# A change to a kernel

A Trainium2 kernel in raw Bass. Each change is traced through the code before it is run; then its result is given, and at the end why.

## The inputs

From the reference program:

~~~python
D_MODEL = 1024
BATCH = 1
SEQ = 512
DEPTH = 1
DEC_BATCH = 1
DEC_SEQ = 256
PAST_LEN = 128
A_HEADS = 4
A_HD = 64
A_VD = 2 * A_HD
A_ROT = A_HD // 4
A_THETA = 500000.0
Q_BLOCK = 128
R_HEADS = 4
R_DK = 64
R_DV = 2 * R_DK
R_CHUNK = 128
R_THETA = 10000.0
N_GROUPS = 4
EXPERTS_PER_GROUP = 8
N_EXPERTS = N_GROUPS * EXPERTS_PER_GROUP
TOP_K = 2
D_EXPERT = 512
EXPERT_BLOCK = 256
EPS = 1e-6
A_QK_W = A_HEADS * 2 * A_HD
A_V_W = A_HEADS * A_VD
R_QK_W = R_HEADS * R_DK
R_V_W = R_HEADS * R_DV
IN_WIDTHS = (A_QK_W, A_QK_W, A_V_W, R_QK_W, R_QK_W, R_V_W, R_V_W, D_MODEL, D_MODEL)
D_IN = sum(IN_WIDTHS)
kernel_name = 'hybrid_diffattn_retention_hmoe'
_drawn_inputs = setup_inputs
def setup_inputs(seed: int = 0) -> dict:
    key = jax.random.key(seed)
    ks = jax.random.split(key, 24)
    f32 = jnp.float32
    def nrm(k, shape, scale):
        return jax.random.normal(k, shape, f32) * scale
    base_decay = jnp.log(-jnp.log1p(-(2.0 ** (-5.0 - jnp.arange(R_HEADS, dtype=f32)))))
    return {
        'x_prompt': nrm(ks[0], (BATCH, SEQ, D_MODEL), 1.0),
        'x_sample': nrm(ks[1], (DEC_BATCH, DEC_SEQ, D_MODEL), 1.0),
        'attn_norm_g': 1.0 + nrm(ks[2], (DEPTH, D_MODEL), 0.02),
        'w_in': nrm(ks[3], (DEPTH, D_MODEL, D_IN), D_MODEL ** -0.5),
        'lam_q1': nrm(ks[4], (DEPTH, A_HD), 0.1),
        'lam_k1': nrm(ks[5], (DEPTH, A_HD), 0.1),
        'lam_q2': nrm(ks[6], (DEPTH, A_HD), 0.1),
        'lam_k2': nrm(ks[7], (DEPTH, A_HD), 0.1),
        'subln_g': 1.0 + nrm(ks[8], (DEPTH, A_VD), 0.02),
        'ret_decay_f': base_decay[None, :] + nrm(ks[9], (DEPTH, R_HEADS), 0.05),
        'ret_decay_b': base_decay[None, :] + nrm(ks[10], (DEPTH, R_HEADS), 0.05),
        'w_pa': nrm(ks[11], (DEPTH, A_V_W, D_MODEL), A_V_W ** -0.5),
        'w_pb': nrm(ks[12], (DEPTH, R_V_W, D_MODEL), R_V_W ** -0.5),
        'w_out': nrm(ks[13], (DEPTH, D_MODEL, D_MODEL), D_MODEL ** -0.5),
        'ffn_norm_g': 1.0 + nrm(ks[14], (DEPTH, D_MODEL), 0.02),
        'w_rg': nrm(ks[15], (DEPTH, D_MODEL, N_GROUPS), D_MODEL ** -0.5),
        'b_rg': nrm(ks[16], (DEPTH, N_GROUPS), 0.01),
        'w_re': nrm(ks[17], (DEPTH, N_GROUPS, D_MODEL, EXPERTS_PER_GROUP), D_MODEL ** -0.5),
        'b_re': nrm(ks[18], (DEPTH, N_GROUPS, EXPERTS_PER_GROUP), 0.01),
        'w1': nrm(ks[19], (DEPTH, N_EXPERTS, D_MODEL, D_EXPERT), D_MODEL ** -0.5),
        'w3': nrm(ks[20], (DEPTH, N_EXPERTS, D_MODEL, D_EXPERT), D_MODEL ** -0.5),
        'w2': nrm(ks[21], (DEPTH, N_EXPERTS, D_EXPERT, D_MODEL), D_EXPERT ** -0.5),
        'final_norm_g': 1.0 + nrm(ks[22], (D_MODEL,), 0.02),
    }
def setup_inputs(seed=0):
    import zlib
    import numpy as np
    out = dict(_drawn_inputs(seed))
    spreads = {}
    factors = {'subln_g': 2.948,
     'b_rg': 15.713,
     'b_re': 7.74,
     'final_norm_g': 22.544,
     'ffn_norm_g': 2.703}
    for name, (base, spread) in spreads.items():
        noise = np.random.default_rng([zlib.crc32(name.encode()), seed]).standard_normal(out[name].shape)
        drawn = base * np.exp(spread * noise) if base else spread * noise
        out[name] = jnp.asarray(drawn.astype(out[name].dtype))
    for name, factor in factors.items():
        out[name] = (out[name] * factor).astype(out[name].dtype)
    return out
~~~

## The kernel

This version passes the check below. Parts that the changes do not touch are left out, as marked.

~~~python
from contextlib import ExitStack
import concourse.bass as bass
from concourse import mybir
F32 = mybir.dt.float32
F32R = mybir.dt.float32r
I32 = mybir.dt.int32
U32 = mybir.dt.uint32
ALU = mybir.AluOpType
ACT = mybir.ActivationFunctionType
AX = mybir.AxisListType
P = 128
D = 1024
KC = D // P
SEQS = (512, 256)
T = sum(SEQS)
NT = T // P
H = 4
HD = 64
VD = 128
# ... lines 20 to 22 left out
NG, EPG = 4, 8
NE = NG * EPG
# ... lines 25 to 32 left out
KB = 1024
RELW = 7 * P
PIECE = 2048
RAWS = 6
HLS = 4
# ... lines 38 to 43 stand in the diff
                  ("cosR", 128), ("sinR", 128), ("e128", NE), ("grank", NG), ("erank", NE),
                  ("iota", P), ("thr", MAXB - 1), ("quart", 3), ("tok", NT)):
    _c[_name] = (_n, _n + _w)
    _n += _w
NCST = _n
def constants():
# ... lines 50 to 55 left out
    put("ident", np.eye(P))
# ... lines 57 to 75 left out
def hybrid_layer(nc, A):
    ctx = ExitStack()
    base = (nc.sbuf_base + 63) // 64 * 64
    RAW_O, HL_O, D_O, E_O = 0, 48 * KB, 112 * KB, 160 * KB
    def at(name, off, shape, dt=F32):
        return nc.alloc_sbuf_tensor_at(name, shape, dt, offset=base + off)
    raw = [at(f"raw{s}", RAW_O + s * 8 * KB, [P, PIECE]) for s in range(RAWS)]
    whi = [at(f"whi{s}", HL_O + s * 8 * KB, [P, PIECE], F32R) for s in range(HLS)]
    wlo = [at(f"wlo{s}", HL_O + (HLS + s) * 8 * KB, [P, PIECE], F32R) for s in range(HLS)]
    xTh = at("xTh", D_O, [P, KC, T], F32R)
    xTl = at("xTl", D_O + 24 * KB, [P, KC, T], F32R)
    oTh = [at(f"oTh{b}", D_O + b * 12 * KB, [P, H, T], F32R) for b in range(2)]
    oTl = [at(f"oTl{b}", D_O + (2 + b) * 12 * KB, [P, H, T], F32R) for b in range(2)]
# ... lines 89 to 104 left out
    rstd = small("rstd", [P, 32])
    rs_a = small("rs_a", [P, 32])
    gsub = small("gsub", [P, 1])
    lamv = small("lamv", [P, 4])
    decay = small("decay", [P, 8])
    mx = small("mx", [P, 2, 2])
# ... lines 111 to 123 left out
    F_O = off[0]
    FREE = 212800 - F_O
    assert FREE >= 36 * KB + 2400, FREE
    xin = at("xin", F_O, [P, NT, D])
    zst = [at(f"zst{s}", F_O + 24 * KB + s * 2 * KB, [P, 512]) for s in range(4)]
    junk = at("junk", F_O + 32 * KB, [P, D])
    rt_sq = at("rt_sq", F_O + 24 * KB, [P, D])
    zrow = at("zrow", F_O + 36 * KB, [P, 256])
    lamr = at("lamr", F_O + 36 * KB, [P, 4, HD])
    rt_v = at("rt_v", F_O + 32 * KB, [P, 4, 128])
    rt_p = at("rt_p", F_O + 36 * KB, [P, 4, 128])
    zqk = [at("zqk0", F_O, [P, 4, 1024]), at("zqk1", RAW_O, [P, 2, 1024])]
    zr = [at("zr0", F_O + 16 * KB, [P, 4, 512]), at("zr1", RAW_O + 8 * KB, [P, 2, 512])]
    zv = [at("zv0", HL_O + 24 * KB, [P, 4, 512]), at("zv1", RAW_O + 12 * KB, [P, 2, 512])]
    zvr = [at("zvr0", HL_O + 32 * KB, [P, 4, 512]), at("zvr1", RAW_O + 16 * KB, [P, 2, 512])]
    zgr = [at("zgr0", HL_O + 40 * KB, [P, 4, 512]), at("zgr1", RAW_O + 20 * KB, [P, 2, 512])]
    silu = [at("silu0", HL_O + 48 * KB, [P, 4, 512]), at("silu1", HL_O + 56 * KB, [P, 2, 512])]
    sqj = at("sqj", HL_O + 60 * KB, [P, 4, VD])
    qkT = at("qkT", HL_O, [P, 2, H, 512])
    rqkT = at("rqkT", HL_O + 16 * KB, [P, 2, 2, 512])
    wdec = at("wdec", RAW_O + 32 * KB, [P, H, RELW])
    prob = [at(f"prob{s}", F_O + s * 4 * KB, [P, 2, 512]) for s in range(2)]
# ... lines 146 to 153 stand in the diff
    xres = at("xres", F_O + 24 * KB, [P, D])
    g2 = at("g2", D_O + 40 * KB, [P, D])
    rT = at("rT", D_O + 44 * KB, [P, KC, P])
    rrow = [at(f"rrow{s}", F_O + (28 + 4 * s) * KB, [P, D]) for s in range(2)]
    wrt = at("wrt", F_O + 36 * KB, [P, KC, NG + NE])
    brt = at("brt", F_O + 36 * KB + 1280, [P, NG + NE])
    lg = at("lg", F_O + 36 * KB + 1536, [P, NT, NG + NE])
# ... lines 161 to 183 left out
    ehi = whi + [at(f"whi{s}", F_O + s % 4 * 8 * KB, [P, PIECE], F32R) for s in (4, 5)]
    elo = wlo + [at(f"wlo{s}", F_O + (2 + s % 4) * 8 * KB, [P, PIECE], F32R) for s in (4, 5)]
    ya = [[at(f"ya{t}{k}", RAW_O + (2 * t + k) * 4 * KB, [P, D]) for k in range(2)] for t in range(NT)]
# ... lines 187 to 189 left out
    ps = [ctx.enter_context(nc.psum_tensor(f"ps{i}", [P, 512], F32)) for i in range(8)]
# ... lines 191 to 193 left out
    ident = C("ident")
    z_d = nc.dram_tensor("z_scratch", [T, D_IN], F32, kind="Internal").ap()
    xn_d = nc.dram_tensor("xn_scratch", [T, D], F32, kind="Internal").ap()
    y_d = nc.dram_tensor("y_scratch", [NB * CAP, D], F32, kind="Internal").ap()
    def sem(name):
        return ctx.enter_context(nc.semaphore(name))
    with ctx:
# ... lines 201 to 204 left out
        s_raw = [sem(f"s_raw{s}") for s in range(RAWS)]
        s_hi = sem("s_hi")
        s_lo = sem("s_lo")
# ... lines 208 to 232 left out
        s_silu = sem("s_silu")
        s_rstd2 = sem("s_rstd2")
        s_ony = sem("s_ony")
# ... lines 236 to 241 stand in the diff
        s_aT = sem("s_aT")
        s_aTc = sem("s_aTc")
        s_o = sem("s_o")
        s_oc = sem("s_oc")
        s_rs = sem("s_rs")
        s_rm = sem("s_rm")
        s_ry = sem("s_ry")
        s_ryc = sem("s_ryc")
        s_on = sem("s_on")
        s_oT = sem("s_oT")
        s_oTh = sem("s_oTh")
        s_oTl = sem("s_oTl")
        s_gl = [sem(f"s_gl{s}") for s in range(2)]
        s_gs = sem("s_gs")
# ... lines 256 to 309 left out
        w_pab = [A[n][0].rearrange("(h p) n -> p h n", p=P) for n in ("w_pa", "w_pb")]
        e_w = {"w1": A["w1"][0].rearrange("e (p c) f -> e p (c f)", c=KC),
               "w3": A["w3"][0].rearrange("e (p c) f -> e p (c f)", c=KC),
# ... lines 313 to 318 stand in the diff
            else:
                eng.wait_ge(s_lo, 5 * b + (PRE + j + (j == 0)))
        SEQ_T0 = (0, 4)
        SEQ_NT = (4, 2)
        ITS = [(s, h, qt) for s in range(2) for h in range(H) for qt in range(SEQ_NT[s])]
        def rotary(eng, link, v, half, cs, sn, tmp):
# ... lines 325 to 332 left out
            eng.tensor_tensor(x1, r[0], r[1], ALU.subtract)
            link(eng.tensor_tensor(x2_, r[2], r[3], ALU.add))
        @block.sync
        def _(sp):
# ... lines 337 to 340 left out
            sp.dma_start(gsub[:, :], A["subln_g"][0].rearrange("(p c) -> p c", c=1)).then_inc(s_par, 16)
# ... lines 342 to 347 left out
            def z_piece(i, j):
                c = bass.ds(i * 1024 + (j // 2) * 512, 512)
                sp.dma_start(raw[j][:, :].rearrange("p (c n) -> p c n", n=512),
# ... lines 351 to 353 left out
            def z_pieces(i):
                for j in range(4):
                    sp.wait_ge(s_lo, 4 * i + (j - 3))
# ... lines 357 to 359 left out
            def z_rows(s, dst, c0, n, done):
                t0, nt = SEQ_T0[s], SEQ_NT[s]
                rows = z_d[t0 * P:(t0 + nt) * P, :].rearrange("(t p) n -> p t n", p=P)
                sp.dma_start(dst[s][:, :, :], rows[:, :, c0:c0 + n]).then_inc(done[s], 16)
# ... lines 364 to 372 left out
            sp.wait_ge(s_lo, ZP)
# ... lines 374 to 378 left out
            def p_piece(p):
                slot = (3 + p) % RAWS
                dst = raw[slot][:, :].rearrange("p (c n) -> p c n", n=512)
                if p < 4:
                    src = w_pab[p % 2][:, :, (p // 2) * 512:(p // 2) * 512 + 512]
                else:
# ... lines 385 to 415 stand in the diff
            sp.dma_start(wrt[:, :, 0:NG], A["w_rg"][0].rearrange("(p c) g -> p c g", c=KC)).then_inc(s_rp, 16)
            for g in range(NG):
                sp.dma_start(wrt[:, :, NG + g * EPG:NG + (g + 1) * EPG],
# ... lines 419 to 428 left out
            def e_pieces(b, e):
                for j in range(6):
                    if not isinstance(b, int):
                        rest_done(sp, b - 1, j)
                    src = e_w[("w1", "w3", "w2")[j // 2]][bass.ds(e, 1), :, (j % 2) * PIECE:(j % 2 + 1) * PIECE]
                    sp.dma_start(raw[j][:, :], src[0]).then_inc(s_raw[j], 16)
            sp.wait_ge(s_lo, PRE)
# ... lines 436 to 451 left out
        def _(pe):
# ... lines 453 to 456 left out
            def input_columns(t):
                pe.wait_ge(s_xs, t + 1)
                for j in range(2):
# ... lines 460 to 462 left out
                    for c in range(4):
                        mm = pe.transpose(ps[4 + n % 4][:, c * P:(c + 1) * P],
                                          xin[:, t, 4 * j + c::KC], ident)
                    mm.then_inc(s_nT, 1)
# ... lines 467 to 469 left out
            def z_chunk(i, m):
                for t in range(NT):
# ... lines 472 to 480 left out
                    for j in range(2):
                        s = 2 * m + j
                        if t == 0:
                            pe.wait_ge(s_lo, 4 * i + (s + 1))
                        for k in range(4):
                            c = 4 * j + k
                            mm = split_mm(bank[:, :], xTh[:, c, t * P:(t + 1) * P], xTl[:, c, t * P:(t + 1) * P],
                                          whi[s][:, k * 512:(k + 1) * 512], wlo[s][:, k * 512:(k + 1) * 512],
                                          c == 0, c == KC - 1)
                        if t == NT - 1 and j == 0:
                            mm.then_inc(s_pe, 1)
                    mm.then_inc(s_zmm, 1)
# ... lines 493 to 497 left out
            def to_columns(s):
                for g in range(12):
# ... lines 500 to 502 left out
                    if g >= 2:
                        pe.wait_ge(s_qTc, G - 1)
                    for t in range(SEQ_NT[s]):
# ... lines 506 to 521 stand in the diff
                i1 = i0 + H * nt
                def scores(n):
                    _, h, qt = ITS[n]
                    if n >= 2:
# ... lines 526 to 533 stand in the diff
                    rows = slice((h % 2) * HD, (h % 2 + 1) * HD)
                    if n >= 1:
                        pe.wait_ge(s_rm, n)
                    pe.matmul(ps[6][:, 0:S], rqkT[rows, 1, h // 2, kt * P:(kt + 1) * P],
                              rqkT[rows, 0, h // 2, 0:S], start=True, stop=True).then_inc(s_rs, 1)
                def values(n):
                    _, h, qt = ITS[n]
                    pe.wait_ge(s_aTc, n + 1)
                    if n >= 1:
                        pe.wait_ge(s_oc, n)
                    for kt in range(nt):
                        mm = pe.matmul(ps[5][:, (n % 4) * VD:(n % 4 + 1) * VD],
                                       attT[n % 2][:, kt * P:(kt + 1) * P],
                                       zv[s][:, kt, h * VD:(h + 1) * VD], start=(kt == 0), stop=(kt == nt - 1))
                    mm.then_inc(s_o, 1)
                def ret_values(n):
                    _, h, kt = ITS[n]
                    pe.wait_ge(s_rm, n + 1)
                    if kt == 0 and 4 * s + h >= 1:
                        pe.wait_ge(s_ryc, 4 * s + h)
                    for qt in range(nt):
                        mm = pe.matmul(ps[7][:, qt * VD:(qt + 1) * VD], smk[n % 2][:, qt * P:(qt + 1) * P],
                                       zvr[s][:, kt, h * VD:(h + 1) * VD], start=(kt == 0 and qt == 0),
                                       stop=(kt == nt - 1 and qt == nt - 1), skip_group_check=True)
                    mm.then_inc(s_ry, 1)
# ... lines 559 to 561 left out
                scores(i0)
                for n in range(i0, i1):
# ... lines 564 to 566 left out
                    if n == i0:
                        pe.wait_ge(s_zlv[s], 16 * 3)
                    if n > i0:
                        values(n - 1)
                        ret_values(n - 1)
                    pe.wait_ge(s_a, n + 1)
                    if n >= 1:
                        pe.wait_ge(s_aTc, n)
# ... lines 575 to 580 stand in the diff
            attend(0, 0)
# ... lines 582 to 609 stand in the diff
                for j in range(2):
                    n = 2 * t + j
                    if n >= 2:
                        pe.wait_ge(s_mTl, n - 1)
                    for c in range(4):
                        mm = pe.transpose(ps[4 + n % 2][:, c * P:(c + 1) * P], mg[:, t, 4 * j + c::KC], ident)
                    mm.then_inc(s_mT, 1)
            def route_columns(t):
# ... lines 618 to 620 left out
                for j in range(2):
                    for c in range(4):
                        mm = pe.transpose(ps[j][:, c * P:(c + 1) * P], rrow[t % 2][:, 4 * j + c::KC], ident)
                    mm.then_inc(s_rTm, 1)
            def logits(t):
# ... lines 626 to 630 left out
                for c in range(KC):
                    mm = pe.matmul(ps[2][:, 0:NG + NE], rT[:, c, :], wrt[:, c, :],
                                   start=(c == 0), stop=(c == KC - 1))
                mm.then_inc(s_lg, 1)
            merged_to_columns(0)
            for t in range(NT):
# ... lines 637 to 639 left out
                for n in range(2):
                    if t >= 1:
                        pe.wait_ge(s_x2, 2 * t + n - 1)
                    for j in range(2):
                        p = 2 * n + j
                        if t == 0:
                            pe.wait_ge(s_lo, ZP + 4 + p + 1)
# ... lines 647 to 653 stand in the diff
                    mm.then_inc(s_w, 1)
                    if t >= 1 and n == 0:
                        route_columns(t - 1)
# ... lines 657 to 663 left out
            for u in range(1, NT + 1):
                mm = pe.matmul(ps[3][:, u * NE:(NT + 1) * NE], C("ones"), picked[:, 0:(NT + 1 - u) * NE],
                               start=False, stop=(u == NT), skip_group_check=True)
            mm.then_inc(s_rk, 1)
# ... lines 668 to 673 left out
            def x_to_columns(b, j):
                pe.wait_ge(s_gx, 16 * b + 16)
                for c in range(4):
                    mm = pe.transpose(ps[2 + j][:, c * P:(c + 1) * P], xg[:, 4 * j + c::KC], ident)
                mm.then_inc(s_eT, 1)
            def e_block(b, last):
                pe.wait_ge(s_eTl, 2 * b + 2)
                for m in range(2):
                    for j in range(2):
                        q = 2 * m + j
                        rest_done(pe, b, q)
                        for k in range(4):
                            c = 4 * j + k
                            mm = split_mm(ps[m][:, :], eTh[:, c, :], eTl[:, c, :],
                                          ehi[q][:, k * 512:(k + 1) * 512], elo[q][:, k * 512:(k + 1) * 512],
                                          c == 0, c == KC - 1)
                        if j == 0:
                            mm.then_inc(s_pe, 1)
                    mm.then_inc(s_h1, 1)
# ... lines 693 to 695 left out
                for c in range(4):
                    mm = pe.transpose(ps[4][:, c * P:(c + 1) * P], hh[:, c::4], ident)
                mm.then_inc(s_hT, 1)
# ... lines 699 to 702 left out
                for j in range(2):
# ... lines 704 to 712 left out
                    for k, n, w in parts:
                        c = 2 * j + k
                        mm = pe.matmul(ps[6 + n][:, :], hTl[:, c, :], ehi[q][:, w], start=False, stop=(c == 3))
                    if j == 0:
                        mm.then_inc(s_pe, 1)
                mm.then_inc(s_y, 1)
# ... lines 719 to 727 left out
        def _(act):
            def hi_piece(slot_raw, use, slot, freed=None):
                act.wait_ge(s_raw[slot_raw], 16 * use)
                if freed is not None:
                    act.wait_ge(*freed)
                act.activation(ehi[slot][:, :], raw[slot_raw][:, :], ACT.Copy).then_inc(s_hi, 1)
            act.wait_ge(s_lame, 1)
            act.activation(lamv[:, 2:4], lamv[:, 0:2], ACT.Exp).then_inc(s_lame, 1)
            act.activation(decay[:, :], decay[:, :], ACT.Exp).then_inc(s_decay, 1)
# ... lines 737 to 742 left out
            for t in range(NT):
                if t in (1, 3):
                    hi_piece(t // 2, 1, t // 2)
                act.mul(xin[:, t, :], xin[:, t, :], rstd[:, t:t + 1]).then_inc(s_xs, 1)
            for n in range(2 * NT):
                act.wait_ge(s_ntc, n + 1)
                act.activation(xTh[:, 4 * (n % 2):4 * (n % 2) + 4, (n // 2) * P:(n // 2 + 1) * P],
                               junk[:, (n % 2) * 512:(n % 2 + 1) * 512].rearrange("p (c k) -> p c k", k=P),
                               ACT.Copy).then_inc(s_nth, 1)
            def z_out(i, m, t):
# ... lines 753 to 757 left out
                act.activation(zst[k][:, :], ps[k][:, :], ACT.Copy).then_inc(s_zev, 1)
            def z_step(i, last=False):
                first = isinstance(i, int) and i == 0
                for m in range(2):
                    for t in range(NT):
                        z_out(i, m, t)
                        if t in (0, 2):
                            j = t // 2
                            if m == 0:
                                hi_piece(2 + j, i + 1, 2 + j,
                                         None if first else (s_zmm, 12 * i) if j else (s_pe, 2 * i))
                            elif not last:
                                hi_piece(j, i + 2, j, (s_zmm, 12 * i + 6) if j else (s_pe, 2 * i + 1))
# ... lines 771 to 774 left out
            act.activation(wdec[:, :, :], wdec[:, :, :], ACT.Exp).then_inc(s_wexp, 1)
            z_step(NCH // 2 - 1, last=True)
            act.wait_ge(s_gsub, 1)
            def columns_out(s):
                S = SEQ_NT[s] * P
                for g in range(12):
# ... lines 781 to 783 left out
                    dst = qkT[:, g // 4, g % 4, 0:S] if g < 8 else rqkT[:, (g - 8) // 2, g % 2, 0:S]
                    act.activation(dst, ps[4 + 2 * (g % 2)][:, 0:S], ACT.Copy).then_inc(s_qTc, 1)
            n_sq = [0]
            def square(src, col):
                q = n_sq[0]
                n_sq[0] += 1
                if q >= 4:
                    act.wait_ge(s_osq, q - 3)
                act.activation(sqj[:, q % 4, :], src, ACT.Square, accum_out=ssq[:, col:col + 1]).then_inc(s_osq, 1)
            def attend(s, i0):
                nt = SEQ_NT[s]
                S = nt * P
                i1 = i0 + H * nt
                def exps(n):
                    act.wait_ge(s_mx, n + 1)
# ... lines 799 to 816 stand in the diff
                        exps(n + 1)
                    if n == 2:
# ... lines 819 to 873 stand in the diff
                for j in range(2):
                    n = 2 * t + j
                    act.wait_ge(s_mT, n + 1)
                    if t >= 2:
                        act.wait_ge(s_w, 2 * (t - 1))
                    act.activation(mTh[t % 2][:, 4 * j:4 * j + 4, :].rearrange("p c k -> p (c k)"),
                                   ps[4 + n % 2][:, :], ACT.Copy).then_inc(s_mTh, 1)
            def route_copy(t):
                for j in range(2):
# ... lines 883 to 885 left out
                    act.activation(rT[:, 4 * j:4 * j + 4, :].rearrange("p c k -> p (c k)"),
                                   ps[j][:, :], ACT.Copy).then_inc(s_rTc, 1)
# ... lines 888 to 902 left out
            act.activation(gq[:, 1, :, :], gq[:, 0, :, :], ACT.Exp).then_inc(s_re, 1)
            act.activation(v6[:, 3, :], v6[:, 2, :], ACT.Exp).then_inc(s_re, 1)
            act.wait_ge(s_nb, 1)
            nb = act.value_load(nbi[0:1, 0:1], min_val=NE, max_val=NB)
            def x_hi(n, j):
                act.wait_ge(s_eT, n * 2 + (j + 1))
                act.activation(eTh[:, 4 * j:4 * j + 4, :].rearrange("p c k -> p (c k)"), ps[2 + j][:, :],
                               ACT.Copy).then_inc(s_eTh, 1)
# ... lines 911 to 914 left out
            def e_block(b, last):
# ... lines 916 to 926 left out
                act.activation(hTh[:, :, :].rearrange("p c k -> p (c k)"), ps[4][:, :], ACT.Copy).then_inc(s_hTh, 1)
# ... lines 928 to 934 left out
                for n in range(2):
                    act.activation(ystage[:, n * 512:(n + 1) * 512], ps[6 + n][:, :], ACT.Copy).then_inc(s_yc, 1)
# ... lines 937 to 950 left out
        def _(dve):
            n_link = [0]
            def link(ins):
# ... lines 954 to 962 stand in the diff
                link(dve.tensor_scalar(v, v, 1.0 / n_mean, EPS, ALU.mult, ALU.add))
                link(dve.tensor_scalar(a.bitcast(I32), v.bitcast(I32), 1, None, ALU.arith_shift_right))
                link(dve.tensor_scalar(y.bitcast(I32), a.bitcast(I32), -1.0, float(0x5f3759df), ALU.mult, ALU.add))
# ... lines 966 to 970 left out
            for k in range(2):
                link(dve.tensor_tensor_reduce(out=lamr[:, 2 * k, :], in0=lamr[:, 2 * k, :], in1=lamr[:, 2 * k + 1, :],
                                              scale=1.0, scalar=0.0, op0=ALU.mult, op1=ALU.add,
# ... lines 974 to 976 left out
            link(dve.tensor_tensor(lamv[:, 0:1], lamv[:, 3:4], lamv[:, 2:3], ALU.subtract))
            link(dve.tensor_scalar(lamv[:, 0:1], lamv[:, 0:1], -LAM_INIT, None, ALU.add))
            link(dve.tensor_scalar(gsub[:, :], gsub[:, :], 1.0 - LAM_INIT, None, ALU.mult))
# ... lines 980 to 982 left out
            for t in range(1, NT, 2):
                dve.wait_ge(s_x[t], 16)
                link(dve.tensor_tensor_reduce(out=rt_sq[:, :], in0=xin[:, t, :], in1=xin[:, t, :], scale=1.0, scalar=0.0,
# ... lines 986 to 989 left out
            for j in range(2):
                lo_piece(j, j, j + 1)
# ... lines 992 to 1002 left out
            for n in range(2 * NT):
# ... lines 1004 to 1006 left out
                sl = (slice(None), slice(4 * (n % 2), 4 * (n % 2) + 4), slice(n // 2 * P, (n // 2 + 1) * P))
                dve.tensor_tensor(xTl[sl], half_columns(n), xTh[sl].bitcast(F32), ALU.subtract).then_inc(s_ntl, 1)
            for j in range(2, 4):
                lo_piece(j, j, j + 1)
            def z_lo(i):
                for j in range(4):
                    lo_piece(j, j, 4 * i + (j + 1))
            for h in range(H):
# ... lines 1015 to 1030 left out
            def attend(s, i0):
                nt = SEQ_NT[s]
                S = nt * P
                i1 = i0 + H * nt
# ... lines 1035 to 1042 stand in the diff
                    dve.wait_ge(s_ex, n + 1)
                    if n >= 2:
                        dve.wait_ge(s_aT, n - 1)
                        dve.wait_ge(s_oc, n - 1)
# ... lines 1047 to 1049 left out
                    dve.scalar_tensor_tensor(out=att[n % 2][:, 0:S], in0=prob[n % 2][:, 1, 0:S],
                                             scalar=rc[:, n % 2, 1:2], in1=prob[n % 2][:, 0, 0:S],
                                             op0=ALU.mult, op1=ALU.add).then_inc(s_a, 1)
                def decayed(n):
                    _, h, kt = ITS[n]
                    dve.wait_ge(s_rs, n + 1)
                    if n >= 2:
                        dve.wait_ge(s_ry, n - 1)
                    dve.scalar_tensor_tensor(out=smk[n % 2][:, 0:S], in0=ps[6][:, 0:S], scalar=HD ** -0.5,
                                             in1=wdec[:, h, (3 - kt) * P:(3 - kt) * P + S],
                                             op0=ALU.mult, op1=ALU.mult).then_inc(s_rm, 1)
# ... lines 1061 to 1073 stand in the diff
                        maxes(n + 1)
# ... lines 1075 to 1119 stand in the diff
                dst = mg[:, k % NT, k // NT * 512:k // NT * 512 + 512]
                if b == 0:
                    dve.wait_ge(s_sgm, k + 1)
                dve.wait_ge(s_gs, n + 1)
                if b == 0:
                    dve.tensor_tensor(dst, ps[n % 4][:, :], g, ALU.mult).then_inc(s_pm, 1)
                else:
                    if k >= 2:
                        dve.wait_ge(s_mgd, k - 1)
# ... lines 1129 to 1139 stand in the diff
                    dve.wait_ge(s_mTh, n + 1)
                    dve.tensor_tensor(mTl[t % 2][:, 4 * j:4 * j + 4, :].rearrange("p c k -> p (c k)"),
                                      ps[4 + n % 2][:, :],
                                      mTh[t % 2][:, 4 * j:4 * j + 4, :].rearrange("p c k -> p (c k)").bitcast(F32),
                                      ALU.subtract).then_inc(s_mTl, 1)
# ... lines 1145 to 1148 left out
            for t in range(NT):
# ... lines 1150 to 1160 left out
                dve.scalar_tensor_tensor(out=rrow[t % 2][:, :], in0=x2[:, t, :], scalar=rstd[:, t:t + 1],
# ... lines 1162 to 1171 left out
            link(dve.tensor_reduce(v6[:, 0, :], grp, AX.X, ALU.max))
# ... lines 1173 to 1259 left out
            def x_lo(n, j):
                dve.wait_ge(s_eTh, n * 2 + (j + 1))
                dve.tensor_tensor(eTl[:, 4 * j:4 * j + 4, :].rearrange("p c k -> p (c k)"), ps[2 + j][:, :],
                                  eTh[:, 4 * j:4 * j + 4, :].rearrange("p c k -> p (c k)").bitcast(F32),
                                  ALU.subtract).then_inc(s_eTl, 1)
            def e_lo(b, j):
                lo_piece(j, j, 6 * b + (PRE + j + 1))
            def e_block(b, last):
# ... lines 1268 to 1276 left out
                dve.tensor_tensor(hTl[:, :, :].rearrange("p c k -> p (c k)"), ps[4][:, :],
                                  hTh[:, :, :].rearrange("p c k -> p (c k)").bitcast(F32),
                                  ALU.subtract).then_inc(s_hTl, 1)
# ... lines 1280 to 1284 left out
            dve.wait_ge(s_lo, PRE + 3)
# ... lines 1286 to 1312 left out
        def _(pool):
# ... lines 1314 to 1321 left out
            def link(ins):
                n_link[0] += 1
                ins.then_inc(s_pl, 1)
                pool.wait_ge(s_pl, n_link[0])
# ... lines 1326 to 1329 left out
            def silu_steps(s):
                pool.wait_ge(s_sg, s + 1)
                pool.tensor_tensor(silu[s][:, :, :], silu[s][:, :, :], zgr[s][:, :, :], ALU.mult).then_inc(s_silu, 1)
# ... lines 1333 to 1350 left out
            for j in range(4):
                pool.wait_ge(s_hi, PRE + j + 1)
                pool.tensor_tensor(elo[j][:, :], raw[j][:, :], ehi[j][:, :].bitcast(F32),
                                   ALU.subtract).then_inc(s_lo1 if j == 1 else s_lo, 1)
# ... lines 1355 to 1382 left out
            with pool.Fori(0, nb - 1) as b:
                pool.wait_ge(s_hi, 6 * b + (PRE + 8))
                pool.tensor_tensor(elo[1][:, :], raw[1][:, :], ehi[1][:, :].bitcast(F32),
                                   ALU.subtract).then_inc(s_lo1, 1)
# ... lines 1387 to 1418 left out
~~~

## The check

Each version is built for the chip and then run in the instruction-level simulator with its race detector on. The run must end, and the outputs must be finite and agree with the reference within bounds. A version can fail by a data race, a semaphore race, a deadlock, NaN or inf, wrong values, a read of memory that it has not written, or a refusal by the build. The simulator fills memory that was never written with NaN and refuses most reads of bytes that still belong to an earlier tile. The race detector takes semaphore waits and drains, with what follows from them, as order. Queue order serves between TensorE's matmuls and transposes, except in the row-tile case below; on another engine it does not order a compute instruction's write after an earlier compute instruction's read, whatever the distance. It also counts as data races, when nothing orders them, two engines on one PSUM bank and 32-partition quadrant, reads included; two matmuls from different row tiles of one tiling mode into one bank and quadrant; and two Pool instructions in which different Q7 cores both read or both write the same 16 partitions, the cores being counted from each operand's start partition. A wait on an engine's compute instruction covers its earlier compute instructions. Most reads of SBUF or PSUM bytes last written under another tensor's name are refused, padding included.

## Change 1, to the kernel above

~~~diff
--- before.py
+++ after.py
@@ -38,6 +38,8 @@
 ZP = 2 * NCH
 PP = 8
 PRE = ZP + PP
+P_HI = (3, 0, 1, 2)
+P_LO = (0, 1, 2, 3)
 _c = {}
 _n = 0
 for _name, _w in (("ident", P), ("tri", P), ("ones", P), ("rel", RELW), ("cosA", 32), ("sinA", 32),
@@ -146,8 +148,8 @@
     att = [at(f"att{s}", F_O + 8 * KB + s * 2 * KB, [P, 512]) for s in range(2)]
     attT = [at(f"attT{s}", F_O + 12 * KB + s * 2 * KB, [P, 512]) for s in range(2)]
     smk = [at(f"smk{s}", F_O + 16 * KB + s * 2 * KB, [P, 512]) for s in range(2)]
-    oun = at("oun", F_O + 20 * KB, [P, 4, 512])
-    yun = at("yun", F_O + 28 * KB, [P, 4, 512])
+    oun = [at("oun0", F_O + 20 * KB, [P, 4, 512]), at("oun1", RAW_O, [P, 2, 512])]
+    yun = [at("yun0", F_O + 28 * KB, [P, 4, 512]), at("yun1", RAW_O + 4 * KB, [P, 2, 512])]
     mg = at("mg", F_O, [P, NT, D])
     gat = [at(f"gat{s}", F_O + (24 + 4 * s) * KB, [P, 2, 512]) for s in range(2)]
     prd = [at(f"prd{s}", F_O + 32 * KB + s * 2 * KB, [P, 512]) for s in range(2)]
@@ -236,6 +238,7 @@
         s_qT = sem("s_qT")
         s_qTc = sem("s_qTc")
         s_sc = sem("s_sc")
+        s_sc0 = sem("s_sc0")
         s_mx = sem("s_mx")
         s_ex = sem("s_ex")
         s_a = sem("s_a")
@@ -313,6 +316,7 @@
                "w2": A["w2"][0].rearrange("e (p c) n -> e p (c n)", c=4)}
         ZEROS = [(q, e, e + 8) for q in range(1, 4) for e in range(0, NE, 8)] + [(q, NE, NB) for q in range(4)]
         NZ = len(ZEROS)
+        O_BANK = ((2, 3), (5, 7))
         def rest_done(eng, b, j):
             if j == 1:
                 eng.wait_ge(s_lo1, b + 1)
@@ -385,31 +389,33 @@
                     q = p - 4
                     src = w_out[:, 4 * (q % 2):4 * (q % 2) + 4, (q // 2) * 512:(q // 2) * 512 + 512]
                 sp.dma_start(dst, src).then_inc(s_raw[slot], 16)
-            p_piece(0)
-            sp.wait_ge(s_rm, 24)
-            p_piece(1)
-            p_piece(2)
-            sp.wait_ge(s_ry, 24)
-            sp.wait_ge(s_o, 24)
-            sp.wait_ge(s_silu, 2)
-            for p in range(3, 6):
-                p_piece(p)
             def gate_half(k):
                 m, t = k // NT, k % NT
-                if k == 0:
-                    sp.wait_ge(s_oTl, 16)
                 if k >= 2:
                     sp.wait_ge(s_mgd, k - 1)
                 rows = z_d[t * P:(t + 1) * P, C_GA:C_GA + 2 * D].rearrange("p (b n) -> p b n", b=2)
                 sp.dma_start(gat[k % 2][:, :, :], rows[:, :, m * 512:(m + 1) * 512]).then_inc(s_gl[k % 2], 16)
+            p_piece(0)
             for k in range(4):
                 sp.wait_ge(s_zst[k], 16 * NCH * NT // 4)
-            for k in range(2 * NT):
+            sp.wait_ge(s_rm, 24)
+            p_piece(1)
+            p_piece(2)
+            sp.wait_ge(s_oTl, 8)
+            gate_half(0)
+            gate_half(1)
+            sp.wait_ge(s_ry, 24)
+            sp.wait_ge(s_o, 24)
+            sp.wait_ge(s_silu, 2)
+            p_piece(4)
+            p_piece(5)
+            sp.wait_ge(s_oT, 16)
+            p_piece(3)
+            for p in range(6, 8):
+                sp.wait_ge(s_lo, ZP + p - 5)
+                p_piece(p)
+            for k in range(2, 2 * NT):
                 gate_half(k)
-                if k == 1:
-                    for p in range(6, 8):
-                        sp.wait_ge(s_lo, ZP + p - 5)
-                        p_piece(p)
             sp.wait_ge(s_mgd, 2 * NT)
             sp.wait_ge(s_ys, 16 * NZ)
             sp.dma_start(g2[:, :], A["ffn_norm_g"].partition_broadcast(P)[:, 0, :]).then_inc(s_rp, 16)
@@ -506,16 +512,20 @@
                         src = zqk[s][:, t, g * P:(g + 1) * P] if g < 8 else zr[s][:, t, (g - 8) * P:(g - 7) * P]
                         mm = pe.transpose(ps[4 + 2 * (g % 2)][:, t * P:(t + 1) * P], src, ident)
                     mm.then_inc(s_qT, 1)
-            def outputs_to_columns(s, b):
-                for h in range(H):
-                    O = 8 * s + 4 * b + h
-                    pe.wait_ge((s_on, s_ony)[b], 4 * s + h + 1)
-                    if h >= 2 or b == 1:
-                        pe.wait_ge(s_oTl, O - 1)
-                    for t in range(SEQ_NT[s]):
-                        mm = pe.transpose(ps[5 + 2 * (h % 2)][:, t * P:(t + 1) * P],
-                                          (oun, yun)[b][:, t, h * VD:(h + 1) * VD], ident)
-                    mm.then_inc(s_oT, 1)
+            def outputs_to_columns(s, b, h):
+                O = 8 * s + 4 * b + h
+                pe.wait_ge((s_on, s_ony)[b], 4 * s + h + 1)
+                if O == 0:
+                    pe.wait_ge(s_ex, 16)
+                elif O == 8:
+                    pe.wait_ge(s_oc, 24)
+                    pe.wait_ge(s_ryc, 8)
+                elif O % 8 >= 2:
+                    pe.wait_ge(s_oTl, O - 1)
+                for t in range(SEQ_NT[s]):
+                    mm = pe.transpose(ps[O_BANK[s][h % 2]][:, t * P:(t + 1) * P],
+                                      (oun, yun)[b][s][:, t, h * VD:(h + 1) * VD], ident)
+                mm.then_inc(s_oT, 1)
             def attend(s, i0):
                 nt = SEQ_NT[s]
                 S = nt * P
@@ -526,8 +536,12 @@
                         pe.wait_ge(s_ex, n - 1)
                     for c in range(2):
                         rows = slice(c * HD, (c + 1) * HD)
-                        mm = pe.matmul(ps[2 * (n % 2) + c][:, 0:S], qkT[rows, 0, h, qt * P:(qt + 1) * P],
+                        out = ps[2 * (n % 2) + c][:, 0:S] if s == 0 else ps[n % 2][:, c * S:(c + 1) * S]
+                        mm = pe.matmul(out, qkT[rows, 0, h, qt * P:(qt + 1) * P],
                                        qkT[rows, 1, h, 0:S], start=True, stop=True)
+                        if s == 1 and c == 0:
+                            mm.then_inc(s_sc0, 1)
+                            pe.wait_ge(s_sc0, n - i0 + 1)
                     mm.then_inc(s_sc, 1)
                 def ret_scores(n):
                     _, h, kt = ITS[n]
@@ -575,6 +589,8 @@
                     for kt in range(nt):
                         mm = pe.transpose(ps[4][:, kt * P:(kt + 1) * P], att[n % 2][:, kt * P:(kt + 1) * P], ident)
                     mm.then_inc(s_aT, 1)
+                    if s == 1:
+                        outputs_to_columns(0, (n - i0) // H, (n - i0) % H)
                 values(i1 - 1)
                 ret_values(i1 - 1)
             to_columns(0)
@@ -582,28 +598,25 @@
             pe.wait_ge(s_aTc, 16)
             pe.wait_ge(s_rm, 16)
             to_columns(1)
-            pe.wait_ge(s_oc, 16)
-            pe.wait_ge(s_ryc, 4)
-            outputs_to_columns(0, 0)
-            outputs_to_columns(0, 1)
+            attend(1, 16)
+            pe.wait_ge(s_oTh, 8)
             pe.wait_ge(s_oTl, 8)
-            attend(1, 16)
-            pe.wait_ge(s_oc, 24)
-            pe.wait_ge(s_ryc, 8)
-            outputs_to_columns(1, 0)
-            outputs_to_columns(1, 1)
-            pe.wait_ge(s_oTh, 16)
-            pe.wait_ge(s_oTl, 16)
             for n in range(4 * NT):
                 t, m = n % (2 * NT) // 2, n // (2 * NT) * 2 + n % 2
+                if n in (2, 4):
+                    for h in range(H):
+                        outputs_to_columns(1, n // 2 - 1, h)
+                if n == 8:
+                    pe.wait_ge(s_oTh, 16)
+                    pe.wait_ge(s_oTl, 16)
                 if n >= 4:
                     pe.wait_ge(s_pm, n - 3)
                 if t == 0:
                     pe.wait_ge(s_lo, ZP + m + 1)
                 for h in range(H):
                     mm = split_mm(ps[n % 4][:, :], oTh[m % 2][:, h, t * P:(t + 1) * P],
-                                  oTl[m % 2][:, h, t * P:(t + 1) * P], whi[m][:, h * 512:(h + 1) * 512],
-                                  wlo[m][:, h * 512:(h + 1) * 512], h == 0, h == H - 1)
+                                  oTl[m % 2][:, h, t * P:(t + 1) * P], whi[P_HI[m]][:, h * 512:(h + 1) * 512],
+                                  wlo[P_LO[m]][:, h * 512:(h + 1) * 512], h == 0, h == H - 1)
                 mm.then_inc(s_gs, 1)
             def merged_to_columns(t):
                 pe.wait_ge(s_mgd, NT + t + 1)
@@ -647,7 +660,8 @@
                         for k in range(4):
                             c = 4 * j + k
                             mm = split_mm(ps[6 + n][:, :], mTh[t % 2][:, c, :], mTl[t % 2][:, c, :],
-                                          whi[p][:, k * 512:(k + 1) * 512], wlo[p][:, k * 512:(k + 1) * 512],
+                                          whi[P_HI[p]][:, k * 512:(k + 1) * 512],
+                                          wlo[P_LO[p]][:, k * 512:(k + 1) * 512],
                                           c == 0, c == KC - 1)
                         if t == NT - 1 and j == 0:
                             mm.then_inc(s_pe, 1)
@@ -799,18 +813,19 @@
                     if n >= 2:
                         act.wait_ge(s_a, n - 1)
                     for c in range(2):
-                        e = act.activation(prob[n % 2][:, c, 0:S], ps[2 * (n % 2) + c][:, 0:S], ACT.Exp,
+                        src = ps[2 * (n % 2) + c][:, 0:S] if s == 0 else ps[n % 2][:, c * S:(c + 1) * S]
+                        e = act.activation(prob[n % 2][:, c, 0:S], src, ACT.Exp,
                                            bias=nm[:, n % 2, c:c + 1], scale=HD ** -0.5,
                                            accum_out=sume[:, n % 2, c:c + 1])
                     e.then_inc(s_ex, 1)
                 def squares(n):
                     _, h, qt = ITS[n]
                     act.wait_ge(s_oc, n + 1)
-                    square(oun[:, qt, h * VD:(h + 1) * VD], 4 * qt + h)
+                    square(oun[s][:, qt, h * VD:(h + 1) * VD], 4 * qt + h)
                     if qt == nt - 1:
                         act.wait_ge(s_ryc, 4 * s + h + 1)
                         for t in range(nt):
-                            square(yun[:, t, h * VD:(h + 1) * VD], 4 * nt + 4 * t + h)
+                            square(yun[s][:, t, h * VD:(h + 1) * VD], 4 * nt + 4 * t + h)
                 exps(i0)
                 for n in range(i0, i1):
                     if n + 1 < i1:
@@ -819,55 +834,67 @@
                         for q in range(2):
                             act.wait_ge(s_zlv[q], 16 * 3)
                             act.activation(silu[q][:, :, :], zgr[q][:, :, :], ACT.Sigmoid).then_inc(s_sg, 1)
+                    if s == 1 and n < i0 + H:
+                        normalise(0, n - i0)
+                    if n == i0 + 4 and s == 1:
+                        act.wait_ge(s_o, 16)
+                        act.wait_ge(s_ry, 16)
+                        hi_piece(3, 6, P_HI[0])
                     if n >= i0 + 2:
                         squares(n - 2)
                     act.wait_ge(s_aT, n + 1)
                     if n >= 2:
                         act.wait_ge(s_o, n - 1)
                     act.activation(attT[n % 2][:, 0:S], ps[4][:, 0:S], ACT.Copy).then_inc(s_aTc, 1)
+                    if s == 1 and n > i0:
+                        columns_hi(0, n - i0 - 1)
                 squares(i1 - 2)
                 squares(i1 - 1)
-            def normalise(s):
-                act.wait_ge(s_rstd2, s + 1)
+            def normalise(s, h):
+                if h == 0:
+                    act.wait_ge(s_rstd2, s + 1)
                 nt = SEQ_NT[s]
-                for h in range(H):
-                    for t in range(nt):
-                        v = oun[:, t, h * VD:(h + 1) * VD]
-                        o = act.mul(v, v, rstd[:, 4 * t + h:4 * t + h + 1])
-                    o.then_inc(s_on, 1)
-            def columns_hi(s, b):
-                for h in range(H):
-                    act.wait_ge(s_oT, 8 * s + 4 * b + h + 1)
-                    cols = slice(SEQ_T0[s] * P, (SEQ_T0[s] + SEQ_NT[s]) * P)
-                    act.activation(oTh[b][:, h, cols], ps[5 + 2 * (h % 2)][:, 0:SEQ_NT[s] * P], ACT.Copy,
-                                   scale=gsub[:, 0:1] if b == 0 else 1.0).then_inc(s_oTh, 1)
+                for t in range(nt):
+                    v = oun[s][:, t, h * VD:(h + 1) * VD]
+                    o = act.mul(v, v, rstd[:, 4 * t + h:4 * t + h + 1])
+                o.then_inc(s_on, 1)
+            def columns_hi(s, q):
+                b, h = q // H, q % H
+                act.wait_ge(s_oT, 8 * s + q + 1)
+                cols = slice(SEQ_T0[s] * P, (SEQ_T0[s] + SEQ_NT[s]) * P)
+                act.activation(oTh[b][:, h, cols], ps[O_BANK[s][h % 2]][:, 0:SEQ_NT[s] * P], ACT.Copy,
+                               scale=gsub[:, 0:1] if b == 0 else 1.0).then_inc(s_oTh, 1)
             columns_out(0)
             attend(0, 0)
             columns_out(1)
-            normalise(0)
-            columns_hi(0, 0)
-            columns_hi(0, 1)
             attend(1, 16)
-            normalise(1)
-            for p in range(2):
-                if p == 0:
-                    act.wait_ge(s_ry, 24)
-                    act.wait_ge(s_o, 24)
-                hi_piece((3 + p) % RAWS, [6, 1][p], p)
-            columns_hi(1, 0)
-            columns_hi(1, 1)
-            for p in range(2, 4):
-                hi_piece((3 + p) % RAWS, [1, 6][p - 2], p)
-            def out_hi(p):
-                hi_piece((3 + p) % RAWS, [6, 6, 7, 2][p - 4], p % 4, (s_gs, (p // 2 - 1) * 2 * NT - (p + 1) % 2))
-            for k in range(2 * NT):
+            columns_hi(0, 7)
+            def gate(k):
                 act.wait_ge(s_gl[k % 2], 16 * (k // 2 + 1))
                 act.activation(gat[k % 2][:, :, :], gat[k % 2][:, :, :], ACT.Sigmoid).then_inc(s_sgm, 1)
+            def merge_hi(p):
+                hi_piece((3 + p) % RAWS, (6, 1, 1, 6, 6, 6, 7, 2)[p], P_HI[p % 4],
+                         (s_gs, (p // 2 - 1) * 2 * NT - (p + 1) % 2) if p >= 4 else None)
+            act.wait_ge(s_o, 24)
+            act.wait_ge(s_ry, 24)
+            merge_hi(1)
+            for h in range(H):
+                normalise(1, h)
+            merge_hi(2)
+            gate(0)
+            gate(1)
+            for q in range(2 * H):
+                columns_hi(1, q)
+            gate(2)
+            gate(3)
+            merge_hi(3)
+            for k in range(4, 2 * NT):
+                gate(k)
                 if k == NT + 1:
-                    out_hi(4)
-                    out_hi(5)
-            out_hi(6)
-            out_hi(7)
+                    merge_hi(4)
+                    merge_hi(5)
+            merge_hi(6)
+            merge_hi(7)
             def e_hi0(j):
                 hi_piece(j, (7, 7, 7, 8, 3, 2)[j], j)
             def merged_hi(t):
@@ -954,9 +981,10 @@
                 n_link[0] += 1
                 ins.then_inc(s_dv, 1)
                 dve.wait_ge(s_dv, n_link[0])
-            def lo_piece(slot_raw, slot, q):
+            def lo_piece(slot_raw, slot, q, slot_hi=None):
                 dve.wait_ge(s_hi, q)
-                dve.tensor_tensor(elo[slot][:, :], raw[slot_raw][:, :], ehi[slot][:, :].bitcast(F32),
+                hi = ehi[slot if slot_hi is None else slot_hi]
+                dve.tensor_tensor(elo[slot][:, :], raw[slot_raw][:, :], hi[:, :].bitcast(F32),
                                   ALU.subtract).then_inc(s_lo, 1)
             def rsqrt(c0, c1, n_mean, link):
                 v, y, a = ssq[:, c0:c1], rstd[:, c0:c1], rs_a[:, c0:c1]
@@ -1035,8 +1063,12 @@
                 def maxes(n):
                     b = 2 * (n % 2)
                     dve.wait_ge(s_sc, n + 1)
-                    dve.tensor_reduce(mx[:, n % 2, 0:1], ps[b][:, 0:S], AX.X, ALU.max)
-                    link(dve.tensor_reduce(mx[:, n % 2, 1:2], ps[b + 1][:, 0:S], AX.X, ALU.max))
+                    if s == 0:
+                        dve.tensor_reduce(mx[:, n % 2, 0:1], ps[b][:, 0:S], AX.X, ALU.max)
+                        link(dve.tensor_reduce(mx[:, n % 2, 1:2], ps[b + 1][:, 0:S], AX.X, ALU.max))
+                    else:
+                        link(dve.tensor_reduce(mx[:, n % 2, :], ps[n % 2][:, 0:2 * S].rearrange("p (c k) -> p c k", c=2),
+                                               AX.X, ALU.max))
                     dve.tensor_scalar(nm[:, n % 2, :], mx[:, n % 2, :], -HD ** -0.5, None,
                                       ALU.mult).then_inc(s_mx, 1)
                 def weights(n):
@@ -1061,13 +1093,15 @@
                 def outputs(n):
                     _, h, qt = ITS[n]
                     dve.wait_ge(s_o, n + 1)
-                    dve.tensor_scalar(oun[:, qt, h * VD:(h + 1) * VD], ps[5][:, (n % 4) * VD:(n % 4 + 1) * VD],
+                    dve.tensor_scalar(oun[s][:, qt, h * VD:(h + 1) * VD], ps[5][:, (n % 4) * VD:(n % 4 + 1) * VD],
                                       rc[:, n % 2, 0:1], None, ALU.mult).then_inc(s_oc, 1)
                     if qt == nt - 1:
                         dve.wait_ge(s_ry, n + 1)
-                        dve.tensor_copy(yun[:, 0:nt, h * VD:(h + 1) * VD],
+                        dve.tensor_copy(yun[s][:, 0:nt, h * VD:(h + 1) * VD],
                                         ps[7][:, 0:S].rearrange("p (t v) -> p t v", v=VD)).then_inc(s_ryc, 1)
                 maxes(i0)
+                if s == 1:
+                    norms(0)
                 for n in range(i0, i1):
                     weights(n)
                     if n + 1 < i1:
@@ -1075,45 +1109,52 @@
                     decayed(n)
                     if n > i0:
                         outputs(n - 1)
+                    if s == 1:
+                        if n < i0 + H:
+                            normalise(0, n - i0)
+                        if n == i0 + 4:
+                            merge_lo(0)
+                        if n > i0:
+                            columns_lo(0, n - i0 - 1)
                 outputs(i1 - 1)
-            def normalise(s):
-                nt = SEQ_NT[s]
-                w = 8 * nt
+            def norms(s):
+                w = 8 * SEQ_NT[s]
                 dve.wait_ge(s_osq, w if s == 0 else 32 + w)
                 rsqrt(0, w, VD, link)
                 dve.sem_inc(s_rstd2, 1)
-                dve.wait_ge(s_silu, s + 1)
-                for h in range(H):
-                    for t in range(nt):
-                        v = yun[:, t, h * VD:(h + 1) * VD]
-                        o = dve.scalar_tensor_tensor(out=v, in0=v, scalar=rstd[:, 4 * nt + 4 * t + h:4 * nt + 4 * t + h + 1],
-                                                     in1=silu[s][:, t, h * VD:(h + 1) * VD],
-                                                     op0=ALU.mult, op1=ALU.mult)
-                    o.then_inc(s_ony, 1)
-            def columns_lo(s, b):
-                for h in range(H):
-                    O = 8 * s + 4 * b + h
-                    dve.wait_ge(s_oTh, O + 1)
-                    cols = slice(SEQ_T0[s] * P, (SEQ_T0[s] + SEQ_NT[s]) * P)
-                    dve.scalar_tensor_tensor(out=oTl[b][:, h, cols], in0=ps[5 + 2 * (h % 2)][:, 0:SEQ_NT[s] * P],
-                                             scalar=gsub[:, 0:1] if b == 0 else 1.0,
-                                             in1=oTh[b][:, h, cols].bitcast(F32),
-                                             op0=ALU.mult, op1=ALU.subtract).then_inc(s_oTl, 1)
+            def normalise(s, h):
+                nt = SEQ_NT[s]
+                if h == 0:
+                    dve.wait_ge(s_silu, s + 1)
+                for t in range(nt):
+                    v = yun[s][:, t, h * VD:(h + 1) * VD]
+                    col = 4 * nt + 4 * t + h
+                    o = dve.scalar_tensor_tensor(out=v, in0=v, scalar=rstd[:, col:col + 1],
+                                                 in1=silu[s][:, t, h * VD:(h + 1) * VD],
+                                                 op0=ALU.mult, op1=ALU.mult)
+                o.then_inc(s_ony, 1)
+            def columns_lo(s, q):
+                b, h = q // H, q % H
+                dve.wait_ge(s_oTh, 8 * s + q + 1)
+                cols = slice(SEQ_T0[s] * P, (SEQ_T0[s] + SEQ_NT[s]) * P)
+                dve.scalar_tensor_tensor(out=oTl[b][:, h, cols], in0=ps[O_BANK[s][h % 2]][:, 0:SEQ_NT[s] * P],
+                                         scalar=gsub[:, 0:1] if b == 0 else 1.0,
+                                         in1=oTh[b][:, h, cols].bitcast(F32),
+                                         op0=ALU.mult, op1=ALU.subtract).then_inc(s_oTl, 1)
+            def merge_lo(p):
+                lo_piece((3 + p) % RAWS, P_LO[p % 4], ZP + p + 1, P_HI[p % 4])
             dve.wait_ge(s_wexp, 1)
             for k in range(4):
                 dve.wait_ge(s_zst[k], 16 * NCH * NT // 4)
             attend(0, 0)
-            normalise(0)
-            columns_lo(0, 0)
-            columns_lo(0, 1)
             attend(1, 16)
-            normalise(1)
-            for p in range(2):
-                lo_piece((3 + p) % RAWS, p, ZP + p + 1)
-            columns_lo(1, 0)
-            columns_lo(1, 1)
-            for p in range(2, 4):
-                lo_piece((3 + p) % RAWS, p, ZP + p + 1)
+            columns_lo(0, 7)
+            dve.wait_ge(s_ony, H)
+            dve.wait_ge(s_on, H)
+            norms(1)
+            merge_lo(1)
+            for h in range(H):
+                normalise(1, h)
             for n in range(4 * NT):
                 k, b = n // 2, n % 2
                 g = gat[k % 2][:, b, :]
@@ -1129,11 +1170,18 @@
                     dve.tensor_tensor(prd[k % 2][:, :], ps[n % 4][:, :], g, ALU.mult).then_inc(s_pm, 1)
                     dve.wait_ge(s_pm, n + 1)
                     dve.tensor_tensor(dst, dst, prd[k % 2][:, :], ALU.add).then_inc(s_mgd, 1)
+                if n == 1:
+                    merge_lo(2)
+                if n in (1, 3):
+                    for h in range(H):
+                        columns_lo(1, n // 2 * H + h)
+                if n == 5:
+                    merge_lo(3)
                 if n == 2 * NT + 5:
-                    for p in range(4, 6):
-                        lo_piece((3 + p) % RAWS, p % 4, ZP + p + 1)
-            for p in range(6, 8):
-                lo_piece((3 + p) % RAWS, p % 4, ZP + p + 1)
+                    merge_lo(4)
+                    merge_lo(5)
+            merge_lo(6)
+            merge_lo(7)
             def merged_lo(t):
                 for j in range(2):
                     n = 2 * t + j
~~~

### Trace

1. Hunks in order.
 - P_HI=(3,0,1,2) and P_LO=(0,1,2,3) separate the hi and lo slots of the merge pieces.
 - oun and yun become pairs: oun1 at RAW_O, yun1 at RAW_O+4K.
 - s_sc0 and O_BANK=((2,3),(5,7)) are new.
 - SP order: p0; p1, p2; gates 0, 1; p4, p5; p3; p6, p7; the other gates.
 - PE: per-head outputs_to_columns, scores of sequence 1 packed in banks 0/1, column work inside attend(1) and the merge loop, P_HI/P_LO indexing.
 - ACT: normalise, columns_hi, hi pieces and gates interleaved.
 - DVE: one-instruction maxes for s=1, norms split off, normalise, columns_lo and merge_lo interleaved.

2. SBUF of oun1/yun1. Each is 2*512*4 = 4096 B, so together they fill RAW_O..8K, the place of zqk1 and raw0. The first write is outputs(16), behind `dve.wait_ge(s_o, n + 1)`=17. PE reaches values(16) after to_columns(1), so zqk1 has been read. The next owner is p3 (slot 0), loaded after `sp.wait_ge(s_oT, 16)`. Every transpose of oun1/yun1 precedes that; the squares precede norms(1), which feeds those transposes. No overlap.

3. Can packed scores collide? c=0 uses rows 0-63 and c=1 rows 64-127, one bank, different row tiles. The Trainium skill's PSUM page makes that a collision if simultaneous. `mm.then_inc(s_sc0, 1)` then `pe.wait_ge(s_sc0, n - i0 + 1)` stands between them: values 1, 4, 8 for n=16, 19, 23, one increment each. The second start clears bits only, and c=0 is already complete, so its 256 columns survive. Bank 0 for n=16: s_ex>=15 covers exps(14). Bank 1 for n=17: s_ex>=16. The reduction reads [P,2,256] into [P,2], is linked, and is legal from PSUM.

4. Banks 2/3 in attend(1). O=0 waits s_ex 16, freeing both banks from exps(15). O=2 waits s_oTl 1 and O=7 waits s_oTl 6: the previous use of the same bank. DVE lo follows ACT hi through s_oTh, so reader pairs are ordered. Without the removed column phase, do banks 5 and 7 hold? values(16) waits s_oc 16, and ret_values(16) waits s_ryc 4. Both close it.

5. Statistics. norms(0) waits s_osq 32. Squares of sequence 1 would overwrite ssq columns 0..15. The first is squares(16) at ACT n=18, after normalise(0,0) waited s_rstd2 1 at n=16, so it follows rsqrt. rstd is rewritten by norms(1) only after `s_ony>=4` and `s_on>=4`. norms(1) needs 32+16=48 squares: 8 + 4*2 = 16 were added. The in-place act.mul after the squares is ordered by s_osq to s_rstd2.

6. Progress in attend(1). At n=16 DVE runs maxes(16), norms(0), weights(16), maxes(17), decayed(16), normalise(0,0). ACT runs exps(16), exps(17), normalise(0,0), the attT copy. PE then transposes q=0. At n=20, PE q=4 needs s_ony 1 and s_oTl 3, the latter from DVE n=19. ACT columns_hi(0,3) needs s_oT 4, from PE n=19. merge_lo(0) needs s_hi ZP+1; ACT issues it after s_o 16, s_ry 16 and raw3, all earlier work. At n=23 PE posts q=7; ACT and DVE finish q=7 after attend. No cycle.

7. Overwritten weight slots.
 - p0: whi3 over zv0, wlo0 over zvr0; s_o/s_ry 16 close both, reaching DVE through s_hi.
 - p1: whi0 over qkT after s_o 24; wlo1 over zgr0, read by Pool, closed by s_silu 1 in normalise(0,0).
 - p2: whi1 over qkT; wlo2 over silu0, read by DVE itself. Queue order would not serve, but `dve.wait_ge(s_ony, H)` does.
 - p3: whi2 over rqkT; wlo3 over silu1/sqj. ACT passes s_oT 16, which PE reached after s_ony 8, and s_osq 48 covers sqj.

8. gat and mg. gat0/gat1 occupy F_O+24K..32K, over oun0/yun0. gate_half(0) waits s_oTl 8, which follows all eight transposes, and the zst waits now precede it. The mg writes follow s_gs, whose PE queue has passed s_a 24 and s_rm 24, hence prob, att and smk are done.

9. Merge loop by hand. n=0: bank 0 is free since s_a 24 follows s_ex 24; banks 2/3 by s_oTl 8. n=1 needs ZP+2, from merge_lo(1). At n=2 PE transposes O=8..11 after s_oc 24 and s_ryc 8. ACT has done normalise(1), merge_hi(2) and gates 0, 1, and enters columns_hi; DVE after n=1 takes merge_lo(2), then lo 0..3. At n=4 O=12..15 come before the s_pm 1 wait; DVE serves lo 4..7 after n=3, needing only gate(1). Then s_oT 16 releases p3; p6 and p7 need ZP+1 and ZP+2, already present; gate_half(2) needs s_mgd 1. ACT gates 2, 3 then merge_hi(3); gate_half(3) needs s_mgd 2, given at n=3. merge_lo(3) after n=5 suffices for PE n=12, 13. n=8 waits 16 on both column semaphores before t=4.

10. Later slots. Freed counts for p4..p7 are 11, 12, 23, 24. Piece 0 is last read at n=10 and piece 2 at n=22, so the counts match under P_HI too. raw uses (6,1,1,6,6,6,7,2) keep the old list for the same pieces. w_out reads P_HI[p], matching pieces 4..7.

11. Expert handover: e_hi0(j) writes whi[j], and whi[0] now holds piece 5, read until t=5, j=1 of n=0, where it formerly held piece 4. A release on the s_pe increment after j=0 alone would be early; a release on s_w would not. The lines calling e_hi0 are left out, so this stays undecided and no fault can be charged.

12. Weighing: no printed access is left unordered and no cycle appears. The riskiest new access is the second score matmul into a shared bank, closed by the s_sc0 wait, followed by wlo2 over silu0, closed by the s_ony wait. The remaining doubt is the unseen release of whi[0]; the forecast is a pass.

Verdict before the run: it passes the check (chance of passing: 70 in 100).

### Result

The version passed the check.

## Why change 1 passed

A near version failed with a data race:

~~~text
PsumBankConflict: PSUM bank conflict (core 0): PE WRITE(ps0) and the earlier PE WRITE(ps0) both use PSUM bank 0, partitions 0-31, and nothing orders them: the earlier instruction is PE instruction #1801 and engine PE is only synchronized with PE instructions through #1800. PSUM collision: two Tensor Engine matmuls from different row tiles (stationary operands at SBUF partitions 0 and 64, tiling mode 64x128) write the same PSUM bank quadrant (partitions 0-127 and 0-127) without ordering. The PE array runs different row tiles of one tiling mode concurrently; on trn2 this is NRT error 1004 (PSUM_COLLISION) at 4 or more fp32 columns per matmul and silently wrong sums at 1-2 columns.
[cut]
~~~

From that version to this one:

~~~diff
--- before.py
+++ after.py
@@ -239,4 +239,5 @@
         s_qTc = sem("s_qTc")
         s_sc = sem("s_sc")
+        s_sc0 = sem("s_sc0")
         s_mx = sem("s_mx")
         s_ex = sem("s_ex")
@@ -539,4 +540,7 @@
                         mm = pe.matmul(out, qkT[rows, 0, h, qt * P:(qt + 1) * P],
                                        qkT[rows, 1, h, 0:S], start=True, stop=True)
+                        if s == 1 and c == 0:
+                            mm.then_inc(s_sc0, 1)
+                            pe.wait_ge(s_sc0, n - i0 + 1)
                     mm.then_inc(s_sc, 1)
                 def ret_scores(n):
~~~

For sequence 1 the change puts both halves of a score pair in one bank: `ps[n % 2][:, c * S:(c + 1) * S]`. The halves read `qkT` rows 0-63 and 64-127, so they are two row tiles. TensorE queue order does not serve between row tiles of one tiling mode: the Trainium skill's PSUM page says two TensorE writes from different row tiles of one tiling mode into one bank and quadrant raise PSUM_COLLISION.

Two lines keep them apart. The c=0 matmul carries `mm.then_inc(s_sc0, 1)`, and `pe.wait_ge(s_sc0, n - i0 + 1)` holds the queue until it completes. Only sequence 1 increments it, once per n, so n=16 waits for 1 and n=23 for 8. The c=1 start clears the bank's written bits but not the finished c=0 data, and nothing accumulates there afterwards.

The near version lacks exactly these lines and the semaphore. Its message names two PE writes of ps0, stationary operands at partitions 0 and 64, tiling mode 64x128, and says PE is synchronized only through #1800 while the earlier write is #1801. That is the c=0/c=1 pair. In sequence 0 the halves went to `ps[2 * (n % 2) + c]`, separate banks, so no such wait was needed.

The trace in hindsight. Step 3 decided it: same bank, different row tiles, closed by the s_sc0 wait, with counts 1, 4 and 8 for n=16, 19 and 23, which recount correctly. Step 4 says "O=2 waits s_oTl 1 and O=7 waits s_oTl 6: the previous use of the same bank", which also recounts. No false step was found. Step 11 rested on left-out lines: the release of whi[0], holding piece 5, before e_hi0. The pass leaves no failure there in the simulated run, though the lines that order it remain unprinted. The bank 2/3, slot and progress doubts of steps 4 to 10 are settled for the simulator; a chip run is not run.

To carry over. When a change packs matmul outputs that had separate PSUM banks into one bank and quadrant, compare the start partitions of the stationary operands: different row tiles of one tiling mode need a completion wait or an explicit drain between the two matmuls, because TensorE queue order does not separate them.
